# A change to a kernel

A Trainium2 kernel in raw Bass. Each change is traced through the code before it is run; then its result is given, and at the end why.

## The inputs

From the reference program:

~~~python
D_MODEL = 1024
BATCH = 1
SEQ = 512
DEPTH = 2
N_A_LAYERS = DEPTH // 2
N_B_LAYERS = DEPTH - N_A_LAYERS
SSM_GROUP = 16
SSM_GROUPS = D_MODEL // SSM_GROUP
SSM_STATE = 64
SSM_CHUNK = 128
DT_MIN = 1e-3
DT_MAX = 1e-1
HEAD_DIM = 64
N_HEADS = D_MODEL // HEAD_DIM
N_KV_HEADS = N_HEADS // 4
GQA_GROUP = N_HEADS // N_KV_HEADS
WINDOW = 128
ATTN_BLOCK = 128
ROPE_THETA = 500000.0
ROT_DIM = HEAD_DIM // 4
D_FF = 4 * D_MODEL
PLE_DIM = 256
RMS_EPS = 1e-6
NEG_INF = -1e30
RET_HEADS = 8
RET_DK = 64
RET_DV = 128
RET_CHUNK = 128
CONV_W = 1024
CONV_K = 3
MLA_HEADS = 8
MLA_NOPE = 128
MLA_ROPE = 64
MLA_DV = 128
Q_LORA = 384
KV_LORA = 256
ROPE_BASE = 10000.0
EPS = 1e-6
N_EVEN = (DEPTH + 1) // 2
N_ODD = DEPTH // 2
RET_QK = RET_HEADS * RET_DK
RET_V = RET_HEADS * RET_DV
EVEN_SPLITS = (RET_QK, RET_QK, RET_V, RET_V, CONV_W, CONV_W, CONV_W, CONV_W)
EVEN_IN = sum(EVEN_SPLITS)
EVEN_MIX = RET_V + CONV_W
MLA_QK = MLA_NOPE + MLA_ROPE
MLA_V = MLA_HEADS * MLA_DV
def setup_inputs(seed=0):
    out = dict(first_inputs(seed))
    for name, value in second_inputs(seed + 1).items():
        if name != "x":
            out[name + "_2"] = value
    return out
def setup_inputs(seed=0):
    import zlib
    import numpy as np
    out = dict(_drawn_inputs(seed))
    spreads = {}
    factors = {'norm_mix': 3.442,
     'ssm_lambda_re': 8.0,
     'kv_norm': 5.161,
     'attn_sinks': 3.323,
     'norm_ple': 8.0,
     'post_norm_2': 2.852,
     'even_conv_b_2': 8.0,
     'ret_gn_2': 5.016,
     'q_a_norm_2': 8.0,
     'kv_a_norm_2': 4.708}
    for name, (base, spread) in spreads.items():
        noise = np.random.default_rng([zlib.crc32(name.encode()), seed]).standard_normal(out[name].shape)
        drawn = base * np.exp(spread * noise) if base else spread * noise
        out[name] = __import__('jax').numpy.asarray(drawn.astype(out[name].dtype))
    for name, factor in factors.items():
        out[name] = (out[name] * factor).astype(out[name].dtype)
    return out
~~~

## The kernel

This version passes the check below. Parts that the changes do not touch are left out, as marked.

~~~python
from contextlib import ExitStack
import numpy as np
import concourse.bass as bass
from concourse import mybir
F32 = mybir.dt.float32
FR = mybir.dt.float32r
I32 = mybir.dt.int32
ALU = mybir.AluOpType
ACT = mybir.ActivationFunctionType
AX_X = mybir.AxisListType.X
P = 128
TOK = 512
D = 1024
KT = D // P
# ... lines 15 to 18 left out
NEG = -1e30
GR, GH, NST = 64, 16, 64
ST = P // GH
# ... lines 22 to 27 left out
HD, NKV, GQA, WIN = 64, 4, 4, 128
NB = TOK // P
RH, RDK = 8, 64
MH, MN, MR = 8, 128, 64
QL, KL = 384, 256
RING = 4
# ... lines 34 to 46 left out
S0, SEG0, OUT0, NSTR, SEGS = {}, {}, {}, {}, {}
# ... lines 48 to 80 left out
class Chain:
    def __init__(self, eng, sem):
        self.eng, self.sem, self.n, self.at = eng, sem, 0, None
    def now(self):
        return self.n if self.at is None else self.n + self.at[0] * self.at[1]
    def link(self, ins):
        ins.then_inc(self.sem, 1)
        self.n += 1
        self.eng.wait_ge(self.sem, self.now())
    def each(self, i, per):
        self.at, self.first = (i, per), self.n
    def done(self, count):
        assert self.n - self.first == self.at[1], (self.n - self.first, self.at[1])
        self.n, self.at = self.first + self.at[1] * count, None
def program(nc, a):
    with ExitStack() as top:
        def sem(name):
            return top.enter_context(nc.semaphore(name))
        def area(stack, name, shape, dt=F32):
            return stack.enter_context(nc.sbuf_tensor(name, shape, dt))
        ps = top.enter_context(nc.psum_tensor("ps", [P, 8, 512], F32))
        NRM, SX, SY, SZ = 4, 5, 6, 7
# ... lines 103 to 106 left out
        with ExitStack() as s5:
# ... lines 108 to 121 left out
            T = area(s5, "T", [P, 2, ST * GH, GR // 2])
# ... lines 123 to 146 left out
        ev = area(main, "ev", [P, 2, TOK])
        sg = area(main, "sg", [P, TOK])
        sq = area(main, "sq", [P, TOK])
        acc = area(main, "acc", [P, TOK])
        std = area(main, "std", [P, TOK])
        rstd = area(main, "rstd", [P, TOK])
        cols = area(main, "cols", [P, 64])
# ... lines 154 to 156 left out
        with ExitStack() as st:
# ... lines 158 to 177 left out
            with ExitStack() as st2:
                ybuf = area(st2, "ybuf", [P, KT, TOK])
        with ExitStack() as st2:
            for k in ("C",):
# ... lines 182 to 185 left out
        with ExitStack() as st:
            qn = area(st, "qn", [P, MH, TOK])
            kn = area(st, "kn", [P, MH, TOK])
# ... lines 189 to 191 left out
            v3 = area(st, "v3", [P, NB, D])
# ... lines 193 to 198 left out
        ybuf3 = sg3
# ... lines 200 to 202 left out
        seg_done = sem("seg_done")
        evac = sem("evac")
        x_hi = sem("x_hi")
        x_lo = sem("x_lo")
        to_act = sem("to_act")
        to_dve = sem("to_dve")
        ssq_ready = sem("ssq_ready")
        sq_used = sem("sq_used")
        sq_made = sem("sq_made")
# ... lines 212 to 217 stand in the diff
        vt_ps = sem("vt_ps")
        vt_done = sem("vt_done")
        silu_done = sem("silu_done")
        dve_ch, act_ch = sem("dve_ch"), sem("act_ch")
        in_cst, in_lam, in_bc, in_x, in_d = sem("in_cst"), sem("in_lam"), sem("in_bc"), sem("in_x"), sem("in_d")
        in_h, in_p, in_pos, in_k = sem("in_h"), sem("in_p"), sem("in_pos"), sem("in_k")
# ... lines 224 to 237 left out
        def C(name):
            return cst[:, CC[name]]
        def gain(name, m):
            return gp[:, GC[name].start + m:GC[name].start + m + 1]
        eps = C("eps")
# ... lines 243 to 245 left out
        U3 = MH * NB
        MSCALE = float(MN + MR) ** -0.5
# ... lines 248 to 250 left out
        def over(x, axis, n):
# ... lines 252 to 254 left out
            return x.to_broadcast(shape)
        def by_group(x):
            return x.rearrange("p (g h) -> p g h", h=GH)
        def matrices(eng, ch, out, tr, pw, pi, first, x, z, gs, op):
            def pws(p):
                return over(p[:, first:first + ST, gs].rearrange("p r g -> p g r"), 3, GH)
# ... lines 261 to 277 left out
        features = ps[:, SY:SZ + 1, :].rearrange("p b (t s c) -> p s c (b t)", t=ST // 2, s=2)
        def by_token(x):
            return x.rearrange("p (c t) -> p c t", t=ST)
        def stats(un, k):
            return cols[:, 8 * (un % SLOTS1) + 2 * k:8 * (un % SLOTS1) + 2 * k + 2]
        def pair_stats(pair, k):
            s0 = 2 * pair % SLOTS1
# ... lines 285 to 290 stand in the diff
        @block.sync
        def _(sp):
            sp.dma_start(lam[:, :, :], a["lam"]).then_inc(in_lam, 16)
            sp.dma_start(cst[:, :], a["cst"]).then_inc(in_cst, 16)
            sp.dma_start(gp[:, :], a["gp"]).then_inc(in_cst, 16)
            sp.dma_start(gch[:, :], a["gch"]).then_inc(in_d, 16)
            sp.dma_start(blk[:, :], a["blk"]).then_inc(in_d, 16)
# ... lines 298 to 304 left out
            def change_over(dst, src, done):
                for b in range(2):
                    sp.dma_start(dst[64 * b:64 * b + 64, :], src[64 - 64 * b:128 - 64 * b, :]).then_inc(done, 16)
# ... lines 308 to 329 left out
            sp.wait_ge(seg_done, SEG0["glu"])
# ... lines 331 to 341 left out
        def _(pool):
            def clear(first, last):
                for lag in range(first, last):
                    done = nc.gpsimd.memset(T[:, lag // ST, GH * (lag % ST):GH * (lag % ST + 1), :], 0.0)
# ... lines 346 to 360 left out
                nc.gpsimd.tensor_tensor(X["P"][1][:, k, :], p_raw[:, k, :], X["P"][0][:, k, :].bitcast(F32), ALU.subtract).then_inc(x_lo, 1)
# ... lines 362 to 368 left out
        def _(act):
            ch = Chain(act, act_ch)
            got = [0]
            nrm = [0]
            xs = [0]
            def split_strip(t, seg, slot=None, turn=None):
# ... lines 375 to 377 left out
                if not isinstance(seg, int) or seg > 0:
                    act.wait_ge(seg_done, seg)
# ... lines 380 to 387 left out
            def answer(ins):
                ins.then_inc(to_dve, 1)
# ... lines 390 to 392 left out
            def high(dst, m, src, scale=None):
                if scale is None:
                    nc.scalar.activation(X[dst][0][:, m, :], src, ACT.Copy).then_inc(x_hi, 1)
                else:
                    nc.scalar.activation(X[dst][0][:, m, :], src, ACT.Copy, scale=scale).then_inc(x_hi, 1)
                xs[0] += 1
            def root(n, bias=eps):
                nrm[0] += 1
                act.wait_ge(nrm_ps, nrm[0])
                nc.scalar.activation(std[:, :], ps[:, NRM, :], ACT.Sqrt, bias=bias, scale=1.0 / n).then_inc(nrm_std, 1)
# ... lines 403 to 409 left out
            nc.scalar.activation(tab[:, 8, :], tab[:, 7, :], ACT.Sin, bias=C("halfpi"), scale=-1.0).then_inc(tabs, 1)
            act.wait_ge(in_x, 16)
            nc.scalar.activation(S[:, :, :], u[:, :, :], ACT.Square).then_inc(sq_x, 1)
# ... lines 413 to 418 left out
            def rotations(q):
# ... lines 420 to 423 left out
                nc.scalar.activation(Wc[:, gs, :], Wc[:, gs, :], ACT.Sin, bias=C("halfpi"), scale=-2 * PI_IN).then_inc(w_ready, 1)
# ... lines 425 to 427 left out
            nc.scalar.activation(ssum[:, 1, :], ssum[:, 0, :], ACT.Sqrt, bias=eps, scale=1.0 / D).then_inc(std_x, 1)
# ... lines 429 to 491 left out
            for m in range(KT):
# ... lines 493 to 495 left out
                act.wait_ge(seg_done, SEG0["glu"] + 2 * m + 1)
# ... lines 497 to 500 left out
            def mlp(layer):
                root(D)
                for kind, c in (("up", 0), ("up", 1), ("down", 0), ("up", 2), ("down", 1), ("up", 3), ("down", 2), ("down", 3)):
                    name = f"{kind}{layer}_{c}"
                    if kind == "up":
                        dst = X[HIDDEN[layer][c % 2]][0]
                        with act.Fori(0, 8 // RING) as i:
                            for j in range(RING):
                                ahead_loop(name, i, j)
                                act.wait_ge(evac, OUT0[name] + RING * i + j + 1)
                                nc.scalar.activation(sg[:, :], ev[:, 0, :], ACT.Square)
                                nc.scalar.activation(dst[:, RING * i + j, :], ev[:, 0, :], ACT.Square).then_inc(x_hi, 1)
# ... lines 513 to 517 left out
                    else:
                        for m in range(KT):
                            ahead(name, m)
                            act.wait_ge(evac, OUT0[name] + m + 1)
                            high("B", m, h[:, m, :], gain(f"ple{layer}", m))
                            answer(nc.scalar.activation(sq[:, :], h[:, m, :], ACT.Square))
            def gate(layer):
                ahead(f"gate{layer}", 0)
                root(D)
                for m in range(KT):
# ... lines 528 to 531 left out
                    act.wait_ge(evac, OUT0[f"gate{layer}"] + m + 1)
# ... lines 533 to 540 left out
                if layer == 1:
                    act.wait_ge(seg_done, SEG0["even"])
                    for m in range(KT):
                        nc.scalar.activation(hsq[:, m, :], h[:, m, :], ACT.Square).then_inc(hsq_made, 1)
            mlp(0)
            gate(0)
            act.wait_ge(seg_done, SEG0["kv"])
# ... lines 548 to 557 left out
            for j in range(2):
                act.wait_ge(vt_ps, j + 1)
                nc.scalar.copy(v1[:, :, j * P:(j + 1) * P], ps[:, NRM, :].rearrange("p (n d) -> p n d", n=NB)).then_inc(vt_done, 1)
            act.dma_start(sq[:, :], a["p"][1, :, 0, :]).then_inc(in_p, 16)
            act.dma_start(acc[:, :], a["p"][1, :, 1, :]).then_inc(in_p, 16)
            def exp1(pair):
                asked()
                for un in (2 * pair, 2 * pair + 1):
                    for n in range(2):
                        last = nc.scalar.activation(sm1[:, un % SLOTS1, n, :], sm1[:, un % SLOTS1, n, :], ACT.Exp, bias=stats(un, NG)[:, n:n + 1],
                                                    scale=float(HD) ** -0.5, accum_out=stats(un, SUM)[:, n:n + 1])
# ... lines 569 to 595 left out
            for m in range(KT):
                ahead("wo", m)
                act.wait_ge(evac, OUT0["wo"] + m + 1)
# ... lines 599 to 608 left out
            act.wait_ge(nrm_ps, nrm[0])
            nc.scalar.activation(sq[:, :], ps[:, SX, :], ACT.Sqrt, bias=eps, scale=1.0 / D).then_inc(nrm_std, 1)
            for l in range(2, 8):
                ahead("even", l)
            def value(n, dst, m, bank=SZ):
                act.wait_ge(vt_ps, n + 1)
                nc.scalar.copy(dst[:, :, m * P:(m + 1) * P], ps[:, bank, :].rearrange("p (n d) -> p n d", n=NB)).then_inc(vt_done, 1)
# ... lines 616 to 620 left out
            for m in range(8):
                ahead("even", 16 + m)
                act.wait_ge(evac, E0 + 16 + m + 1)
                nc.scalar.activation(sgr[:, m, :], ev[:, m % 2, :], ACT.Silu).then_inc(silu_done, 1)
            def head_squares(hh):
                act.wait_ge(r_ps, hh + 1)
                nc.scalar.activation(sq[:, :], ps[:, (SZ, SY)[hh % 2], :], ACT.Square).then_inc(ssq_ready, 1)
            for t in range(8):
# ... lines 629 to 633 left out
                if t % 2:
                    root(P)
# ... lines 636 to 638 left out
                answer(nc.scalar.activation(cy[:, :], cu[:, 0:TOK], ACT.Identity, bias=gain("cb", t), scale=gain("cw", t)))
                if t % 2:
                    act.wait_ge(r_out, 2 * jp + 1)
                    root(P)
                ahead("even", 24 + 4 * t + 3)
                act.wait_ge(evac, E0 + 24 + 4 * t + 4)
                answer(nc.scalar.activation(sg[:, :], ev[:, 0, :], ACT.Silu))
                asked()
                high("A", t, cy[:, :])
            act.wait_ge(seg_done, SEG0["eout"])
# ... lines 649 to 662 stand in the diff
                asked()
                high("A", m, h[:, m, :], gain("pre1", m))
                if m >= 2:
                    act.wait_ge(sq_used, m - 1)
                nc.scalar.activation(squares[m % 2][:, :], h[:, m, :], ACT.Square).then_inc(sq_made, 1)
            root(D)
            O0 = OUT0["odd"]
            for m in range(5):
# ... lines 671 to 678 stand in the diff
            root(KL)
            for l in range(NSTR["kvb"]):
                ahead("kvb", l)
            for m in range(8):
                value(10 + m, v3, m, (SZ, NRM)[m % 2])
            def exp3(un):
                n, q0 = (un % NB + 1) * P, 8 * (un % SLOTS)
                asked()
                answer(nc.scalar.activation(sm3[:, un % SLOTS, 0:n], sm3[:, un % SLOTS, 0:n], ACT.Exp, bias=cols[:, q0 + 1:q0 + 2],
                                            scale=MSCALE, accum_out=cols[:, q0 + 2:q0 + 3]))
            def gates(m):
                act.wait_ge(evac, OUT0["mgate"] + m + 1)
# ... lines 691 to 693 left out
            for un in range(U3):
                n = (un % NB + 1) * P
# ... lines 696 to 698 left out
                nc.scalar.copy(ev[:, un % 2, 0:n], ps[:, 2 + un % 2, 0:n]).then_inc(pt_ready, 1)
                if un % NB == 0 and un:
                    gates(un // NB - 1)
                if un % NB == 1 and un > NB:
                    act.wait_ge(o_out, un // NB)
                    high("C", un // NB - 1, sg[:, :])
                if un % NB == 2:
                    ahead("mgate", un // NB)
# ... lines 707 to 713 stand in the diff
            nrm = [0]
            def product(slot, k, bank, xh, xl, first, last):
                w = slice(k * P, (k + 1) * P)
                out = ps[:, bank, :]
                nc.tensor.matmul(out, whi[:, slot, w], xh, start=first, stop=False)
                nc.tensor.matmul(out, whi[:, slot, w], xl, start=False, stop=False)
                return nc.tensor.matmul(out, wlo[:, slot, w], xh, start=False, stop=last)
            def short_strip(name, l, per, k_tiles, x, xt, x0=0, banks=None):
                slot = (S0[name] + l) % RING
                pe.wait_ge(lo_ready, S0[name] + l + 1)
                for q in range(per):
                    o = OUT0[name] + per * l + q
# ... lines 726 to 731 left out
                    last.then_inc(seg_done, 1)
            pe.wait_ge(in_d, 32)
            pe.wait_ge(in_cst, 32)
            def transpose_inputs(sl):
                pe.wait_ge(e_ready, sl + 1)
                for half in range(2):
                    if sl:
                        pe.wait_ge(et_sb, 2 * sl - 1 + half)
                    for g in range(4):
                        last = nc.tensor.transpose(ps[:, 2 + half, g * P:(g + 1) * P], E[:, sl % 2, 4 * half + g, :], C("ident"))
# ... lines 742 to 788 left out
                    last = nc.tensor.transpose(ps[:, SY + t // 4, t % 4 * P:(t % 4 + 1) * P], yt[:, pair % 2, t, :, :].rearrange("p g h -> p (g h)"), C("ident"))
# ... lines 790 to 800 left out
            def strip(name, l, j, x, xt, step=1, each=None):
                slot, bank = (S0[name] + j) % RING, (OUT0[name] + j) % RING
                pe.wait_ge(lo_ready, S0[name] + l + 1)
                pe.wait_ge(evac, OUT0[name] + l - RING + 1)
# ... lines 805 to 810 left out
                last.then_inc(seg_done, 1)
            def first_strips(name, n, x, xt, step=1, each=None):
                pe.wait_ge(lo_ready, S0[name] + n)
                pe.wait_ge(evac, OUT0[name] + n - RING)
                for k in range(KT):
                    pe.wait_ge(x_lo, xt + step * k + 1)
                    for l in range(n):
                        last = product((S0[name] + l) % RING, k, (OUT0[name] + l) % RING, X[x][0][:, k, :], X[x][1][:, k, :], k == 0, k == KT - 1)
                        if k == KT - 1:
                            last.then_inc(seg_done, 1)
                    if each is not None:
                        each(k)
            def strip_part(name, l, part, x, bank=NRM, ahead=0):
                slot = (S0[name] + l) % RING
                if part == 0:
                    pe.wait_ge(lo_ready, S0[name] + l + 1)
                    pe.wait_ge(evac, OUT0[name] + l - ahead)
                for k in (2 * part, 2 * part + 1):
                    last = product(slot, k, bank, X[x][0][:, k, :], X[x][1][:, k, :], k == 0, k == KT - 1)
                if part == 3:
                    last.then_inc(seg_done, 1)
            def add_squares(k):
                pe.wait_ge(sq_made, k + 1)
                last = nc.tensor.matmul(ps[:, NRM, :], C("ones"), squares[k % 2][:, :], start=(k == 0), stop=(k == KT - 1))
                last.then_inc(sq_used if k < KT - 1 else nrm_ps, 1)
# ... lines 836 to 845 left out
            def norm(src=None, bank=NRM):
                nrm[0] += 1
                pe.wait_ge(ssq_ready, nrm[0])
                nc.tensor.matmul(ps[:, bank, :], C("ones"), acc[:, :] if src is None else src, start=True, stop=True).then_inc(nrm_ps, 1)
            def mlp(layer):
                for kind, c in (("up", 0), ("up", 1), ("down", 0), ("up", 2), ("down", 1), ("up", 3), ("down", 2), ("down", 3)):
                    if kind == "up":
                        strips(f"up{layer}_{c}", MLP_IN[layer], XT[f"mlp{layer}"], between=None if c else norm)
# ... lines 854 to 859 stand in the diff
                for k in range(n):
                    last = nc.tensor.transpose(ps[:, bank, k * P:(k + 1) * P], src[:, k * P:(k + 1) * P], C("ident"))
                return last
            short_strip("proj0", 1, 4, 2, "P", XT["p0"])
            strips("glu", "B", XT["y"], n=16)
            mlp(0)
            first_strips("kv", 3, "A", XT["kvq"])
            norm()
            strip("kv", 3, 3, "A", XT["kvq"])
            strip("q", 0, 0, "C", XT["kvq"] + 8)
            pe.wait_ge(evac, OUT0["q"] + 1)
            partners(0, "perm1", kv1[:, 0, :], SX)
            partners(1, "perm1", kv1[:, 1, :], SY)
# ... lines 873 to 876 left out
            partners(2, "perm1", q1[:, 0, :], SZ)
            pe.wait_ge(vt_done, 2)
            def query_half(m, half, part):
                if 2 * half + part == 0 and m >= 2:
                    pe.wait_ge(rope_done, 3 + m - 2)
                strip_part("q", m, 2 * half + part, "C", QB[m % 2], 1)
            def query_partners(m):
                pe.wait_ge(evac, OUT0["q"] + m + 1)
# ... lines 885 to 915 left out
            def out_part(l, k):
# ... lines 917 to 923 left out
                if k == KT - 1:
                    last.then_inc(seg_done, 1)
# ... lines 926 to 953 left out
                        last = nc.tensor.transpose(ps[:, 2 + un % 2, k * P:(k + 1) * P], sm1[:, un % SLOTS1, k // 2, k % 2 * P:(k % 2 + 1) * P], C("ident"))
# ... lines 955 to 977 left out
            nc.tensor.matmul(ps[:, SX, :], C("ones"), acc[:, :], start=True, stop=True).then_inc(nrm_ps, 1)
            for l in range(3, 8):
                even(l)
            for m in range(8):
# ... lines 982 to 985 left out
                if m:
                    pe.wait_ge(evac, OUT0["even"] + 8 + m)
                    if m > 1:
                        pe.wait_ge(vt_done, 2 + m - 1)
                    transposes(ev[:, (m - 1) % 2, :], SZ).then_inc(vt_ps, 1)
            pe.wait_ge(evac, OUT0["even"] + 16)
            pe.wait_ge(vt_done, 2 + 7)
            transposes(ev[:, 1, :], SZ).then_inc(vt_ps, 1)
# ... lines 994 to 1017 left out
            def ret_out(jp, b):
# ... lines 1019 to 1021 left out
                for n in range(NB):
                    cc = slice(n * P, (n + 1) * P)
                    nc.tensor.matmul(ps[:, (SZ, SY)[b], cc], v2[:, n, hh * P:(hh + 1) * P], ev[:, 1, cc], start=(n == 0), stop=False)
                for n in range(1, NB):
                    cc = slice(n * P, (n + 1) * P)
                    last = nc.tensor.matmul(ps[:, (SZ, SY)[b], cc], acc[r, cc], q2[r, jp, cc], start=False, stop=(n == NB - 1))
                last.then_inc(r_ps, 1)
            for l in range(32):
# ... lines 1030 to 1037 left out
                elif l % 8 == 4:
                    norm(sq[:, :])
                    ret_out(jp, 1)
                elif l % 8 == 5:
                    norm(sq[:, :])
            with pe.Fori(0, 2) as i:
                for j in range(8):
                    slot, bank = (S0["eout"] + j) % RING, (OUT0["eout"] + j // 2) % RING
                    pe.wait_ge(lo_ready, S0["eout"] + j + 1 + 8 * i)
                    if j % 2 == 0:
                        pe.wait_ge(evac, OUT0["eout"] + j // 2 - RING + 1 + 4 * i)
                    x, xt = ("A", XT["conv"]) if j % 2 == 0 else ("C", XT["ret"])
                    for k in range(KT):
                        if j < 2:
# ... lines 1052 to 1058 stand in the diff
                if l == 2:
                    pe.wait_ge(evac, OUT0["odd"] + 1)
                    partners(18, "perm2", kr, SX)
            norm()
            for l in range(NSTR["qb"]):
                short_strip("qb", l, 2, 3, "L", XT["lat"])
            norm()
            for l in range(NSTR["kvb"]):
                short_strip("kvb", l, 4, 2, "L", XT["lat"], 3)
                pe.wait_ge(evac, OUT0["kvb"])
# ... lines 1069 to 1071 left out
            for m in range(8):
                pe.wait_ge(evac, OUT0["kvb"] + 8 + m + 1)
# ... lines 1074 to 1077 left out
                transposes(sm3[:, m % SLOTS, :], (SZ, NRM)[m % 2]).then_inc(vt_ps, 1)
            pe.wait_ge(evac, OUT0["mgate"])
            def scores3(un):
                hh, n = un // NB, un % NB
# ... lines 1082 to 1085 left out
                nc.tensor.matmul(ps[:, un % 2, 0:keys], qn[:, hh, qs], kn[:, hh, 0:keys], start=True, stop=False)
                nc.tensor.matmul(ps[:, un % 2, 0:keys], qr[:, hh // 2, qs], krz[:, hh % 2, 0:keys], start=False, stop=True).then_inc(sc_ps, 1)
            def values3(un):
                hh, n = un // NB, un % NB
# ... lines 1090 to 1092 left out
                for kb in range(n + 1):
                    last = nc.tensor.matmul(ps[:, SX + hh % 2, n * P:(n + 1) * P], v3[:, kb, hh * P:(hh + 1) * P], ev[:, un % 2, kb * P:(kb + 1) * P],
                                            start=(kb == 0), stop=(kb == n))
                if n == NB - 1:
# ... lines 1097 to 1100 left out
            for un in range(U3):
                strip_part("mgate", un // 4, un % 4, "A")
                if un + 3 < U3:
                    scores3(un + 3)
                pe.wait_ge(p_ready, U1 + un + 1)
                if un >= 2:
                    pe.wait_ge(pt_ready, U1 + un - 1)
                transposes(sm3[:, un % SLOTS, :], 2 + un % 2, un % NB + 1).then_inc(pt_ps, 1)
                if un:
# ... lines 1110 to 1121 stand in the diff
            dt, lr, th, y, r, mag, sn, cs, ar, ai, den, inv, nr, cr, ci, t1, t2, m8, tn = (
                t(k) for k in (0, 1, 2, 3, 4, 5, 6, 8, 9, 10, 11, 12, 13, 14, 15, 18, 19, M8, 21))
            lre, lim = lam[:, 0, :], lam[:, 1, :]
            dve.wait_ge(in_lam, 16)
            dve.wait_ge(tabs, 1)
            V.tensor_tensor(lr, lre, dt, ALU.mult)
            ch.link(V.tensor_tensor(th, lim, dt, ALU.mult))
            def reduce_angle(x, k):
                ch.link(V.tensor_scalar(k, x, 1.0 / TWO_PI, ROUND, ALU.mult, ALU.add))
                ch.link(V.tensor_scalar(k, k, ROUND, None, ALU.subtract))
                for part in (PI_A, PI_B, PI_C):
                    ch.link(V.scalar_tensor_tensor(x, k, -part, x, ALU.mult, ALU.add))
# ... lines 1134 to 1141 left out
            V.tensor_tensor(den, t1, t2, ALU.add)
            ch.link(V.tensor_scalar(nr, ar, 1.0, None, ALU.subtract))
            V.reciprocal(inv, den)
            V.tensor_tensor(t1, nr, lre, ALU.mult)
            ch.link(V.tensor_tensor(t2, ai, lim, ALU.mult))
            ch.link(V.tensor_tensor(cr, t1, t2, ALU.add))
# ... lines 1148 to 1187 left out
            def scan(sl):
# ... lines 1189 to 1196 left out
                V.tensor_tensor_scan(z2[:, :], dec[:, :, :].rearrange("p g c -> p (g c)"), z1[:, :], 0.0, ALU.mult, ALU.add).then_inc(z_ready, 1)
# ... lines 1198 to 1205 left out
            def inputs(sl):
# ... lines 1207 to 1212 left out
                matrices(V, ch, E[:, sl % 2, :, :].rearrange("p g n -> p (g n)"), bt[:, :], pEr, sEi, 0, b1, b2, gs, ALU.add).then_inc(e_ready, 1)
# ... lines 1214 to 1227 left out
            V.tensor_reduce(ssum[:, 0, :], ps[:, NRM, :].rearrange("p (g c) -> p c g", c=NC), AX_X, ALU.add).then_inc(ss_x, 1)
# ... lines 1229 to 1232 left out
            V.tensor_scalar(bC[:, 0, :], bC[:, 0, :], C("sgn"), None, ALU.mult).then_inc(c_ready, 1)
# ... lines 1234 to 1240 left out
            for sl in range(NSL):
                if sl in (NSL // 2, NSL - 1):
                    b = int(sl == NSL - 1)
                    dve.wait_ge(k_out, b + 1)
                    V.tensor_tensor(kst[0:GH, b, :, :], kst[0:GH, b, :, :], skip[:, b, :, :], ALU.add).then_inc(kst_ready, 1)
# ... lines 1246 to 1257 left out
            def answered():
                given[0] += 1
                dve.wait_ge(to_dve, given[0])
            def out_ready(name, o, ends=1):
                dve.wait_ge(seg_done, SEG0[name] + ends * (o + 1))
# ... lines 1263 to 1273 left out
            def start_sum():
                V.memset(acc[:, :], 0.0).then_inc(acc_add, 1)
                adds[0] += 1
            def add_square(last):
                dve.wait_ge(acc_add, adds[0])
                V.tensor_tensor(acc[:, :], acc[:, :], sq[:, :], ALU.add).then_inc(ssq_ready if last else acc_add, 1)
                adds[0] += not last
            def root(dst=rstd):
                nrm[0] += 1
                dve.wait_ge(nrm_std, nrm[0])
                ch.link(V.reciprocal(dst[:, :], std[:, :]))
            def scaled(name, o, dst, ends=1, at=None, by=None):
                out_ready(name, o, ends)
                V.tensor_tensor(dst, bank(name, o) if at is None else ps[:, at, :], (rstd if by is None else by)[:, :], ALU.mult).then_inc(evac, 1)
            def rotate(n, src, dst, part_bank, cos, sin, s1, s2):
# ... lines 1289 to 1291 left out
                V.tensor_tensor(dst, s1, s2, ALU.add).then_inc(rope_done, 1)
# ... lines 1293 to 1320 left out
            for m in range(KT + 1):
# ... lines 1322 to 1327 left out
                if m < KT:
                    answered()
                    out_ready("glu", 2 * m + 1)
                    V.tensor_tensor(ev[:, 0, :], bank("glu", 2 * m + 1), sg[:, :], ALU.mult).then_inc(evac, 2)
                if m < KT:
                    dve.wait_ge(evac, OUT0["glu"] + 2 * m + 2)
                    ask(V.tensor_tensor(h[:, m, :], h[:, m, :], ev[:, 0, :], ALU.add))
                    dve.wait_ge(to_act, asks[0])
            def mlp(layer):
                root()
                for kind, c in (("up", 0), ("up", 1), ("down", 0), ("up", 2), ("down", 1), ("up", 3), ("down", 2), ("down", 3)):
                    name = f"{kind}{layer}_{c}"
                    if kind == "up":
                        x = X[HIDDEN[layer][c % 2]]
                        with dve.Fori(0, 8 // RING) as i:
                            for j in range(RING):
                                o = RING * i + j
                                dve.wait_ge(seg_done, SEG0[name] + o + 1)
                                V.scalar_tensor_tensor(ev[:, 0, :], bank(name, j), 0.0, rstd[:, :], ALU.max, ALU.mult).then_inc(evac, 1)
                                dve.wait_ge(x_hi, xs[0] + o + 1)
                                V.tensor_tensor(x[1][:, o, :], sg[:, :], x[0][:, o, :].bitcast(F32), ALU.subtract).then_inc(x_lo, 1)
                        xs[0] += 8
                    elif c < CHUNKS - 1:
                        with dve.Fori(0, 8 // RING) as i:
                            for j in range(RING):
                                o = RING * i + j
                                dve.wait_ge(seg_done, SEG0[name] + o + 1)
                                V.tensor_tensor(h[:, o, :], bank(name, j), h[:, o, :], ALU.add).then_inc(evac, 1)
                    else:
                        dve.wait_ge(evac, OUT0[name])
                        start_sum()
                        for m in range(KT):
                            out_ready(name, m)
                            V.tensor_tensor(h[:, m, :], bank(name, m), h[:, m, :], ALU.add).then_inc(evac, 1)
                            dve.wait_ge(evac, OUT0[name] + m + 1)
# ... lines 1363 to 1365 left out
            def gate(layer):
# ... lines 1367 to 1383 left out
                for m in range(KT + 1):
# ... lines 1385 to 1388 left out
                    if m < KT:
# ... lines 1390 to 1392 left out
                        dve.wait_ge(to_act, asks[0])
# ... lines 1394 to 1398 left out
            dve.wait_ge(seg_done, SEG0["kv"])
# ... lines 1400 to 1403 left out
            dve.wait_ge(evac, OUT0["q"] + 1)
# ... lines 1405 to 1411 left out
            def masked_max(pair):
# ... lines 1413 to 1416 left out
                V.tensor_tensor(sm1[:, s0:s0 + 2, :, 0:256], ps[:, 0:2, :].rearrange("p b (n k) -> p b n k", n=2), over(msk, 1, 2), ALU.add).then_inc(sc_out, 1)
# ... lines 1418 to 1420 left out
            def reciprocals(pair):
                answered()
                un = 2 * pair + 1
                V.reciprocal(pair_stats(pair, RC), pair_stats(pair, SUM)).then_inc(rc_ready, 1)
# ... lines 1425 to 1431 left out
            dve.wait_ge(evac, OUT0["q"] + 2)
            rotate_q(1)
            masked_max(1)
            for pair in range(PAIRS):
# ... lines 1436 to 1439 left out
                if pair % 2 == 1 and m < KT:
                    dve.wait_ge(rope_done, 2 + m)
                    dve.wait_ge(evac, OUT0["q"] + m + 1)
# ... lines 1443 to 1455 left out
            for m in range(KT):
                out_ready("wo", m)
                V.tensor_tensor(h[:, m, :], bank("wo", m) if m >= 2 else ps[:, QB[m], :], h[:, m, :], ALU.add).then_inc(evac, 1)
                dve.wait_ge(evac, OUT0["wo"] + m + 1)
# ... lines 1460 to 1471 left out
            V.scalar_tensor_tensor(acc2, acc[:, :], EPS, acc2, ALU.mult, ALU.add).then_inc(ssq_ready, 2)
            root()
            nrm[0] += 1
            for o in range(8):
                scaled("even", o, (q2 if o < 4 else k2)[:, o % 4, :])
                if o == 3:
                    dve.wait_ge(nrm_std, nrm[0])
# ... lines 1479 to 1483 left out
            for m in range(8):
# ... lines 1485 to 1488 left out
                if m == 0:
                    dve.wait_ge(evac, OUT0["even"] + 8)
# ... lines 1491 to 1503 left out
            def masked_scores(jp, b):
# ... lines 1505 to 1507 left out
                V.tensor_tensor(by_chunk(ev[:, 1, :]), by_chunk(ps[:, (SZ, SY)[b], :]), over(rmask[:, hh, :], 1, NB), ALU.mult).then_inc(rs_sb, 1)
# ... lines 1509 to 1528 left out
            def head_out(jp, b):
                hh = 2 * jp + b
                nrm[0] += 1
                dve.wait_ge(nrm_std, nrm[0])
                ch.link(V.reciprocal(std[:, :], std[:, :]))
                ch.link(V.tensor_tensor(std[:, :], ps[:, (SZ, SY)[b], :], std[:, :], ALU.mult))
                V.scalar_tensor_tensor(sgr[:, hh, :], std[:, :], gain("gn", hh), sgr[:, hh, :], ALU.mult, ALU.mult).then_inc(r_out, 1)
            for k in range(8):
                o, jp = 24 + 4 * k, k // 2
                scaled("even", o, cu[:, 2:])
                scaled("even", o + 1, ev[:, 0, :])
                dve.wait_ge(evac, E0 + o + 2)
                ask(V.tensor_tensor(cu[:, 2:], cu[:, 2:], ev[:, 0, :], ALU.mult))
# ... lines 1542 to 1545 left out
                dve.wait_ge(to_act, asks[0])
                scaled("even", o + 2, ev[:, 0, :])
                answered()
                ch.link(V.scalar_tensor_tensor(cy[:, :], cu[:, 1:TOK + 1], gain("cw", 8 + k), cy[:, :], ALU.mult, ALU.add))
                ch.link(V.scalar_tensor_tensor(cy[:, :], cu[:, 2:TOK + 2], gain("cw", 16 + k), cy[:, :], ALU.mult, ALU.add))
                ch.link(V.tensor_tensor(cy[:, :], cy[:, :], ev[:, 0, :], ALU.mult))
# ... lines 1552 to 1555 left out
                scaled("even", o + 3, ev[:, 0, :])
                answered()
                ask(V.tensor_tensor(cy[:, :], cy[:, :], sg[:, :], ALU.mult))
                dve.wait_ge(to_act, asks[0])
                low("A", k, cy[:, :])
                if k % 2 == 0:
                    masked_scores(jp, 1)
            dve.wait_ge(r_out, RH)
            for hh in range(RH):
                low("C", hh, sgr[:, hh, :])
            def post(name, buf, g, ends):
                start_sum()
# ... lines 1568 to 1583 stand in the diff
                        else:
                            last.then_inc(fin, 1)
                    if m and name == "eout":
                        dve.wait_ge(to_act, asks[0] - (m < KT))
                        low("A", m - 1, h[:, m - 1, :], gain("pre1", m - 1))
            post("eout", ybuf, "post0", 2)
            root()
            scaled("odd", 0, kr)
# ... lines 1592 to 1599 stand in the diff
                    dve.wait_ge(rope_ps, 19)
                    ch.link(V.tensor_tensor(ev[:, 1, :], ps[:, SX, :], rsin[:, :], ALU.mult))
                    for b in range(2):
                        r, z = slice(64 * b, 64 * b + 64), slice(64 - 64 * b, 128 - 64 * b)
# ... lines 1604 to 1614 stand in the diff
            dve.wait_ge(x_lo, xs[0])
            for l in range(NSTR["kvb"]):
                for q in range(4):
                    o = 4 * l + q
                    if o < 8:
                        scaled("kvb", o, kn[:, o, :], by=sq)
                    else:
                        if o >= 8 + SLOTS:
                            dve.wait_ge(vt_ps, 10 + o - 8 - SLOTS + 1)
                        scaled("kvb", o, sm3[:, o % SLOTS, :], by=sq)
                rotate(19 + l, qr[:, l, :], qr[:, l, :], ps[:, SX + l % 2, :], rcos[:, :], rsin[:, :], ev[:, 0, :], ev[:, 1, :])
                dve.wait_ge(rope_done, 20 + l)
            dve.wait_ge(evac, OUT0["mgate"])
            dve.wait_ge(vt_ps, 18)
            dve.wait_ge(in_cm, 16)
            def masked_max3(un):
                n, q0 = (un % NB + 1) * P, 8 * (un % SLOTS)
                dve.wait_ge(sc_ps, PAIRS + un + 1)
                V.tensor_tensor(sm3[:, un % SLOTS, 0:n], ps[:, un % 2, 0:n], cm[:, TOK - n:TOK], ALU.add).then_inc(sc_out, 1)
                dve.wait_ge(sc_out, PAIRS + un + 1)
                ch.link(V.tensor_reduce(cols[:, q0:q0 + 1], sm3[:, un % SLOTS, 0:n], AX_X, ALU.max))
                ask(V.tensor_scalar(cols[:, q0 + 1:q0 + 2], cols[:, q0:q0 + 1], -MSCALE, None, ALU.mult))
            def normed3(un):
                n, q0 = (un % NB + 1) * P, 8 * (un % SLOTS)
                answered()
                ch.link(V.reciprocal(cols[:, q0 + 3:q0 + 4], cols[:, q0 + 2:q0 + 3]))
                V.tensor_scalar(sm3[:, un % SLOTS, 0:n], sm3[:, un % SLOTS, 0:n], cols[:, q0 + 3:q0 + 4], None, ALU.mult).then_inc(p_ready, 1)
            def gated(hh):
                dve.wait_ge(o_ps, KT + hh + 1)
                dve.wait_ge(silu_done, 8 + hh + 1)
                V.tensor_tensor(sg[:, :], ps[:, SX + hh % 2, :], sg3[:, hh, :], ALU.mult).then_inc(o_out, 1)
# ... lines 1646 to 1665 left out
def constants():
# ... lines 1667 to 1702 left out
    gen, first = np.where(band, 0.0, NEG), np.where(band & (kj >= P), 0.0, NEG)
# ... lines 1704 to 1714 left out
def layouts(v):
# ... lines 1716 to 1743 left out
    def cols(x):
# ... lines 1745 to 1778 left out
~~~

## The check

Each version is built for the chip and then run in the instruction-level simulator with its race detector on. The run must end, and the outputs must be finite and agree with the reference within bounds. A version can fail by a data race, a semaphore race, a deadlock, NaN or inf, wrong values, a read of memory that it has not written, or a refusal by the build. The simulator fills memory that was never written with NaN and refuses most reads of bytes that still belong to an earlier tile.

## Change 1, to the kernel above

~~~diff
--- before.py
+++ after.py
@@ -212,6 +212,7 @@
         hsq_made = sem("hsq_made")
         nrm_ps = sem("nrm_ps")
         nrm_std = sem("nrm_std")
+        last_sq, tok_rc, nrm_bc = sem("last_sq"), sem("tok_rc"), sem("nrm_bc")
         acc_add = sem("acc_add")
         rope_ps = sem("rope_ps")
         rope_done = sem("rope_done")
@@ -285,6 +286,7 @@
             return cols[:, 8 * s0:8 * (s0 + 2)].rearrange("p (s k) -> p s k", s=2)[:, :, 2 * k:2 * k + 2]
         MX, NG, SUM, RC = range(4)
         finpre, eps2 = cols[:, 0:KT], cols[:, KT:KT + 1]
+        tok_std, tok_rstd = cols[:, 48:48 + NB], cols[:, 48 + NB:48 + 2 * NB]
         acc2 = cu[:, 2:]
         hsq = v2[:, :, :].rearrange("p n (a t) -> p (n a) t", a=2)
         block = top.enter_context(nc.Block())
@@ -649,14 +651,20 @@
             for hh in range(RH):
                 act.wait_ge(r_out, hh + 1)
                 high("C", hh, sgr[:, hh, :])
-            def post(name):
+            def post(name, ends):
                 for m in range(KT):
                     for l in ((2 * m, 2 * m + 1) if name == "eout" else (m,)):
                         ahead(name, l)
-                    act.wait_ge(evac, OUT0[name] + m + 1)
-                    answer(nc.scalar.activation(sq[:, :], (ybuf if name == "eout" else ybuf3)[:, m, :], ACT.Square))
-                root(D)
-            post("eout")
+                    if m < KT - 1:
+                        act.wait_ge(evac, OUT0[name] + m + 1)
+                        answer(nc.scalar.activation(sq[:, :], (ybuf if name == "eout" else ybuf3)[:, m, :], ACT.Square))
+                nrm[0] += 1
+                act.wait_ge(seg_done, SEG0[name] + ends * KT)
+                act.wait_ge(ssq_ready, nrm[0])
+                nc.scalar.activation(sq[:, :], ps[:, (OUT0[name] + KT - 1) % RING, :], ACT.Square).then_inc(last_sq, 1)
+                act.wait_ge(nrm_ps, nrm[0])
+                nc.scalar.activation(tok_std, ps[:, SZ, 0:NB], ACT.Sqrt, bias=eps, scale=1.0 / D).then_inc(nrm_std, 1)
+            post("eout", 2)
             act.dma_start(cm[:, :], a["cm"]).then_inc(in_cm, 16)
             ahead("odd", 0)
             for m in range(KT):
@@ -671,8 +679,8 @@
                 ahead("odd", 1 + m)
                 act.wait_ge(evac, O0 + 1 + m + 1)
                 high("L", m, kn[:, m, :], gain("qa", m) if m < 3 else gain("kva", m - 3))
-                answer(nc.scalar.activation(sq[:, :], kn[:, m, :], ACT.Square))
-                if m == 2:
+                answer(nc.scalar.activation((rstd if m == 4 else sq)[:, :], kn[:, m, :], ACT.Square))
+                if m == 3:
                     root(QL)
             for l in range(NSTR["qb"]):
                 ahead("qb", l)
@@ -707,7 +715,7 @@
             gates(MH - 1)
             act.wait_ge(o_out, MH)
             high("C", MH - 1, sg[:, :])
-            post("oout")
+            post("oout", 1)
             assert xs[0] == XT["oo"] + 8
         @block.tensor
         def _(pe):
@@ -854,6 +862,20 @@
                     else:
                         strips(f"down{layer}_{c}", HIDDEN[layer][c % 2], XT[f"hid{layer}_{c}"])
                 strips(f"gate{layer}", "B", XT[f"gate{layer}"], between=norm)
+            def token_norm(i):
+                def token_sums(x, first, last):
+                    for j in range(NB):
+                        done = nc.tensor.matmul(ps[:, SZ, j:j + 1], x[:, j * P:(j + 1) * P], C("ones")[:, 0:1], start=first and j == 0, stop=last and j == NB - 1)
+                    return done
+                nrm[0] += 1
+                pe.wait_ge(ssq_ready, nrm[0])
+                token_sums(acc, True, False)
+                pe.wait_ge(last_sq, i + 1)
+                token_sums(sq, False, True).then_inc(nrm_ps, 1)
+                pe.wait_ge(tok_rc, i + 1)
+                for j in range(NB):
+                    last = nc.tensor.matmul(ps[:, SY, j * P:(j + 1) * P], tok_rstd[:, j:j + 1].to_broadcast([P, P]), C("ident"), start=True, stop=True)
+                last.then_inc(nrm_bc, 1)
             def partners(n, perm, src, bank):
                 nc.tensor.matmul(ps[:, bank, :], C(perm), src, start=True, stop=True).then_inc(rope_ps, 1)
             def transposes(src, bank, n=NB):
@@ -1052,7 +1074,7 @@
                             pe.wait_ge(x_lo, xt + k + 1)
                         last = product(slot, k, bank, X[x][0][:, k, :], X[x][1][:, k, :], j % 2 == 0 and k == 0, j % 2 == 1 and k == KT - 1)
                     last.then_inc(seg_done, 1)
-            norm()
+            token_norm(0)
             first_strips("odd", 2, "A", XT["odd"], each=add_squares)
             for l in range(2, NSTR["odd"]):
                 strip("odd", l, l, "A", XT["odd"])
@@ -1110,12 +1132,12 @@
                     values3(un - 1)
             values3(U3 - 1)
             strips("oout", "C", XT["oo"])
-            norm()
+            token_norm(1)
         @block.vector
         def _(dve):
             ch = Chain(dve, dve_ch)
             V = nc.vector
-            asks, given, nrm = [0], [0], [0]
+            asks, given, nrm, norms = [0], [0], [0], [0]
             xs = [XT["y"]]
             def t(k):
                 return tab[:, k, :]
@@ -1568,16 +1590,22 @@
                 for m in range(KT):
                     out_ready(name, m, ends)
                     V.tensor_copy(buf[:, m, :], bank(name, m)).then_inc(evac, 1)
-                    answered()
-                    add_square(m == KT - 1)
-                root()
+                    if m < KT - 1:
+                        answered()
+                        add_square(m == KT - 2)
+                nrm[0] += 1
+                dve.wait_ge(nrm_std, nrm[0])
+                norms[0] += 1
+                V.reciprocal(tok_rstd, tok_std).then_inc(tok_rc, 1)
+                dve.wait_ge(nrm_bc, norms[0])
+                dve.wait_ge(evac, OUT0[name] + KT)
                 for m in range(KT + 1):
                     if m < KT:
                         if m >= 2 and name == "eout":
                             dve.wait_ge(to_act, asks[0] - 1)
                         elif m >= 2:
                             dve.wait_ge(fin, m - 1)
-                        ch.link(V.scalar_tensor_tensor(ev[:, m % 2, :], buf[:, m, :], gain(g, m), rstd[:, :], ALU.mult, ALU.mult))
+                        ch.link(V.scalar_tensor_tensor(ev[:, m % 2, :], buf[:, m, :], gain(g, m), ps[:, SY, :], ALU.mult, ALU.mult))
                         last = V.tensor_tensor(h[:, m, :], h[:, m, :], ev[:, m % 2, :], ALU.add)
                         if name == "eout":
                             ask(last)
@@ -1592,8 +1620,11 @@
             start_sum()
             for m in range(5):
                 scaled("odd", 1 + m, kn[:, m, :])
+                if m == 4:
+                    root(sg)
                 answered()
-                add_square(m in (2, 4))
+                if m < 3:
+                    add_square(m == 2)
                 low("L", m, kn[:, m, :], gain("qa", m) if m < 3 else gain("kva", m - 3))
                 if m == 1:
                     V.tensor_tensor(ev[:, 0, :], kr[:, :], rcos[:, :], ALU.mult)
@@ -1604,11 +1635,8 @@
                         V.memset(krz[z, b, :], 0.0)
                         last = V.tensor_tensor(krz[r, b, :], ev[r, 0, :], ev[r, 1, :], ALU.add)
                     last.then_inc(rope_done, 1)
-                if m == 2:
-                    dve.wait_ge(nrm_ps, nrm[0] + 1)
-                    start_sum()
+            V.tensor_tensor(acc[:, :], sq[:, :], rstd[:, :], ALU.add).then_inc(ssq_ready, 1)
             dve.wait_ge(rope_done, 19)
-            root(sg)
             for o in range(12):
                 scaled("qb", o, qn[:, o, :] if o < 8 else qr[:, o - 8, :], by=sg)
             root(sq)
~~~

### Trace

1. The diff, hunk by hunk.
 - New semaphores `last_sq`, `tok_rc`, `nrm_bc`.
 - `tok_std`, `tok_rstd`: columns 48..51 and 52..55 of `cols` ([P, 64]).
 - ACT `post(name, ends)`: squares 0..6 go to `sq` through `answer`. Square 7 is read straight from PSUM after waits on `seg_done` and `ssq_ready`. Then a root of `ps[:, SZ, 0:NB]`.
 - ACT latent loop: square 4 goes to `rstd`; `root(QL)` moves from m=2 to m=3.
 - ACT calls `post("oout", 1)`.
 - PE gains `token_norm`, with banks SZ and SY; it replaces `norm()` after eout and after oout.
 - DVE: counter `norms`; `post` with seven added squares, a reciprocal of four columns, and `ps[:, SY, :]` as the scale.
 - DVE latent loop: `root(sg)` at m=4, sums for m<3, then `acc = sq + rstd`.

2. Legality and arithmetic of `token_norm`. `token_sums(acc, ...)` puts column sums of 128 tokens on the partitions, one column for each j=0..3. The first matmul (j=0) has `start=True`, which clears the bank's bits; columns 1..3 find them clear and overwrite. The four matmuls over `sq` then add. The Trainium skill's PSUM page states these bit rules, and the columns are disjoint. The broadcast matmul has lhsT[k, m] = tok_rstd[k, j] and rhs = identity, so out[m, t] = tok_rstd[t, j]: correct. Operands are SBUF in, PSUM out. `scalar_tensor_tensor` takes one PSUM tensor, which is allowed.

3. Who writes `tok_std` and `tok_rstd` before they are read? ACT writes `tok_std` and increments `nrm_std`. DVE waits on that and writes `tok_rstd` with `tok_rc`. PE waits for `tok_rc` at i+1 = 1, then 2. DVE waits for `nrm_bc` at norms = 1, then 2. These counts agree.

4. Latent loop: may `rstd` be overwritten by square 4? ACT waits for `evac` at O0+6, raised by DVE's `scaled("odd", 5, ...)`, the last reader of `rstd` there. Square 3 stays in `sq`, since ACT's m=4 writes elsewhere. `acc = sq + rstd` follows `root(sg)`, so PE's first latent sum has already read `acc`; `answered()` at m=4 covers both squares. PE reaches that norm after DVE's m=2 sum, and ACT's `root(QL)` comes after four squares. No cycle appears here.

5. ACT's square 7 against DVE's copy, at eout. ACT waits `ssq_ready`, raised by DVE's add for m=6, and `seg_done`, then reads bank (OUT0+7)%RING. DVE's next trip, m=7, waits only `out_ready` and reads the same bank with `tensor_copy`. Does anything order the two reads? No printed line does. The Trainium skill's PSUM page counts reads against reads of one bank and quadrant by two engines as a collision. The bytes are not changed by either, so a detector of memory races need not object; this remains a possible finding.

6. The count behind ACT's new wait. The line is `act.wait_ge(ssq_ready, nrm[0])`, where `nrm` is ACT's own counter. ACT's `root` uses that counter for `act.wait_ge(nrm_ps, nrm[0])`, so it counts `nrm_ps` increments. Do `nrm_ps` and `ssq_ready` always move together? PE's `norm` waits once on `ssq_ready` and increments `nrm_ps` once. But `add_squares` ends with `last.then_inc(sq_used if k < KT - 1 else nrm_ps, 1)`: its norm takes no `ssq_ready`. Its squares come through `sq_made`.

7. Let ACT's counter be n at eout. Before it the visible norms pair up: head norms go through `then_inc(ssq_ready, 1)` and `norm(sq[:, :])`, and the double norm before "even" has `then_inc(ssq_ready, 2)` with two norms taken by DVE. Some of ACT's lines there are left out, so equality to n rests on this pairing. At eout DVE's add at m=6 brings `ssq_ready` to n, and ACT passes.

8. From eout to oout, by hand.
 - `root(D)` after the `pre1` loop: ACT counter n+1. PE raises `nrm_ps` through `add_squares`; `ssq_ready` stays n. DVE's part is `root()` and `scaled("odd", 0, kr)`, with no increment.
 - `root(QL)`: ACT n+2. DVE's `add_square(m == 2)` brings `ssq_ready` to n+1.
 - `root(KL)`: ACT n+3. DVE's `acc = sq + rstd` brings `ssq_ready` to n+2.
 - `post("oout", 1)`: ACT n+4. DVE's `add_square` at m=KT-2=6 brings `ssq_ready` to n+3.
 So ACT waits for n+4 while n+3 is the last value given.

9. Can any later line raise it? DVE, after m=7's copy, waits `nrm_std`, which ACT would give only after its wait. PE's counter does not include the `add_squares` norm, so its `token_norm(1)` passes `ssq_ready` at n+3, does the sums of `acc`, then stops at `pe.wait_ge(last_sq, 2)`, which ACT would raise. ACT waits on `ssq_ready`, PE on ACT, DVE on ACT. No printed producer remains: the three stand for ever. Were the hidden count one lower at eout, oout would balance, but ACT's eout wait would be met early and its write to `sq` could meet DVE's read. The printed pairing points to the stall.

10. The remaining waits in `post` close: `evac` at `OUT0[name] + KT` orders the eighth copy before `buf` is read, and `start_sum` for the latents follows the roots that cover PE's reads of `acc`.

11. Weighing. The two reads of one bank at eout are possible trouble, dependent on how reads are treated. The short count at oout does not depend on timing: the wait is one above all that is ever given. The forecast is a run that stops in the last norm with ACT waiting on `ssq_ready`.

Verdict before the run: it deadlocks (chance of passing: 6 in 100).

### Result

The version failed with a data race.

~~~text
PsumBankConflict: PSUM bank conflict (core 0): Activation READ(ps) and the earlier DVE READ(ps) both use PSUM bank 3, partitions 0-31, and nothing orders them: the earlier instruction is DVE instruction #997 and engine Activation is only synchronized with DVE instructions through #996.
Prior Instruction I-13157 : DVE TensorCopy wait:S[seg_done]>=268 out=[dt.float32@ybuf_set+3584:[[4096, 128], [1, 512]]] in=[dt.float32@ps_set+1536:[[4096, 128], [1, 512]]]  update:S[evac]++1
Current Instruction I-2425 : ACT Activation wait:S[ssq_ready]>=16 out=[dt.float32@sq_set:[[512, 128], [1, 512]]] in=[dt.float32@ps_set+1536:[[4096, 128], [1, 512]], 0, 1, 0] func=ActivationFunctionType.Square  update:S[last_sq]++1
~~~

## Trying a fix

Step 5 found this race: bank 3 is `(OUT0[name] + KT - 1) % RING`, and ACT's `ssq_ready>=16` covers DVE only through #996, not copy #997. Steps 6 to 9 hold for the hidden stall at oout. Likely also, left-out `mgate` lines still need the `rstd` that square 4 overwrites.

~~~diff
--- before.py
+++ after.py
@@ -661,5 +661,5 @@
                 nrm[0] += 1
                 act.wait_ge(seg_done, SEG0[name] + ends * KT)
-                act.wait_ge(ssq_ready, nrm[0])
+                act.wait_ge(ssq_ready, nrm[0] - (name == "oout"))
                 nc.scalar.activation(sq[:, :], ps[:, (OUT0[name] + KT - 1) % RING, :], ACT.Square).then_inc(last_sq, 1)
                 act.wait_ge(nrm_ps, nrm[0])
@@ -680,5 +680,5 @@
                 act.wait_ge(evac, O0 + 1 + m + 1)
                 high("L", m, kn[:, m, :], gain("qa", m) if m < 3 else gain("kva", m - 3))
-                answer(nc.scalar.activation((rstd if m == 4 else sq)[:, :], kn[:, m, :], ACT.Square))
+                answer(nc.scalar.activation(ev[:, 1, :] if m == 4 else sq[:, :], kn[:, m, :], ACT.Square))
                 if m == 3:
                     root(QL)
@@ -1590,4 +1590,6 @@
                 for m in range(KT):
                     out_ready(name, m, ends)
+                    if m == KT - 1:
+                        dve.wait_ge(last_sq, norms[0] + 1)
                     V.tensor_copy(buf[:, m, :], bank(name, m)).then_inc(evac, 1)
                     if m < KT - 1:
@@ -1636,5 +1638,5 @@
                         last = V.tensor_tensor(krz[r, b, :], ev[r, 0, :], ev[r, 1, :], ALU.add)
                     last.then_inc(rope_done, 1)
-            V.tensor_tensor(acc[:, :], sq[:, :], rstd[:, :], ALU.add).then_inc(ssq_ready, 1)
+            V.tensor_tensor(acc[:, :], sq[:, :], ev[:, 1, :], ALU.add).then_inc(ssq_ready, 1)
             dve.wait_ge(rope_done, 19)
             for o in range(12):
~~~

DVE's eighth copy now follows ACT's square through `last_sq` at 1 and 2, in both posts. ACT's square needs only the earlier add and PE's strip, so no cycle arises. At oout ACT waits for 19, which DVE gives. `ev[:, 1, :]` is free after the `kr` rotation, and its next writer is DVE after the sum, so `rstd` survives. The left-out uses of `rstd` and `ev`, and the norm counts, remain the risk. Chance of passing: 84 in 100.

The patched version passed the check.

The run confirms that the patched version passes the check; it was not run on a chip. Ordering the eighth copy behind `last_sq` cures the bank fault and gives up only the overlap of copy and square; the direct PSUM read stays. No run tested the count or `ev[:, 1, :]` hunk alone, so neither the stall nor the harm to `rstd` is proven. The `rstd` part, marked likely, was a guess at left-out lines.

## Why change 1 failed

The rule that decides the case is in the message and on the Trainium skill's PSUM page: two engines on one bank and quadrant must be ordered, two reads included.

Before the change ACT squared `ybuf` or `ybuf3`, behind `act.wait_ge(evac, OUT0[name] + m + 1)`, so in `post` only DVE read that bank.

On a chip, reads that overlap would be harmed: that page measured ScalarE read with VectorE read raising `PSUM_COLLISION`, with mostly wrong data.

The trace in hindsight. Step 5 found the exact pair and that nothing orders it, then assumed that "a detector of memory races need not object" because no bytes change. The PSUM page it cited counts reads against reads, and the check covers bank conflicts. Step 11 then ranked the unordered reads, met at `eout`, below a stall that comes only at `oout`.

The stall of steps 8 and 9 fits the printed counts, but the failing run stopped before it could show. The patched version removes it with `nrm[0] - (name == "oout")`.

Step 4 called `scaled("odd", 5, ...)` the last reader of `rstd` "there" and asked no further. `mgate` uses the same input "A", and the latent roots go to `sg` and `sq`, which suggests that `rstd` must survive. Overwriting it is likely a third fault, shown by no run. The patched version puts that square in `ev[:, 1, :]` and adds it from there.

To carry over. When a change makes a second engine read or write a PSUM bank, check that semaphore waits, directly or through a chain, order it with every other engine's access to that bank and quadrant, reads included.
